# A change to a kernel

A Trainium2 kernel in raw Bass. Each change is traced through the code before it is run; then its result is given, and at the end why.

## The inputs

From the reference program:

~~~python
D_MODEL = 1024
BATCH = 1
SEQ = 256
DEPTH = 2
GRID_W = 64
WIN_H_MAX = 8
WIN_W = 16
COL_BLOCK = 16
COL_SLAB = 32
NA_HEADS = 8
NA_HEAD_DIM = 64
NA_WIDTH = NA_HEADS * NA_HEAD_DIM
GLA_HEADS = 4
GLA_DK = 64
GLA_DV = 128
GLA_QK_WIDTH = GLA_HEADS * GLA_DK
GLA_V_WIDTH = GLA_HEADS * GLA_DV
GLA_GATE_RANK = 16
GLA_TAU = 16.0
GLA_CHUNK = 64
MIX_WIDTH = NA_WIDTH + GLA_V_WIDTH
IN_SPLITS = (NA_WIDTH, NA_WIDTH, NA_WIDTH,
             GLA_QK_WIDTH, GLA_QK_WIDTH,
             GLA_V_WIDTH, GLA_V_WIDTH,
             GLA_GATE_RANK, GLA_GATE_RANK)
IN_WIDTH = sum(IN_SPLITS)
D_FF = 2816
EPS = 1e-6
NEG_INF = -1e30
D_MIX = D_MODEL
HEAD_DIM = 64
FOX_WIDTH = D_MIX // 4
DIL_WIDTH = D_MIX // 4
HGRN_WIDTH = D_MIX // 2
FOX_HEADS = FOX_WIDTH // HEAD_DIM
DIL_HEADS = DIL_WIDTH // HEAD_DIM
HGRN_EXPAND = 128
HGRN_HEADS = HGRN_WIDTH // HGRN_EXPAND
HGRN_VDIM = HGRN_WIDTH // HGRN_HEADS
HGRN_FDIM = HGRN_HEADS * HGRN_EXPAND
HGRN_CHUNK = 64
Q_BLOCK = 128
def setup_inputs(seed=0):
    out = dict(first_inputs(seed))
    for name, value in second_inputs(seed + 1).items():
        if name != "x":
            out[name + "_2"] = value
    return out
def setup_inputs(seed=0):
    import zlib
    import numpy as np
    out = dict(_drawn_inputs(seed))
    spreads = {}
    factors = {'ffn1_norm': 3.252,
     'na_gain': 2.78,
     'b_gate_f': 3.546,
     'b_gate_b': 3.711,
     'gla_gain': 5.325,
     'ffn2_norm': 5.462,
     'ffn1_norm_2': 4.959,
     'mix_norm_2': 3.894,
     'hgrn_lower_bounds_2': 33.114,
     'hgrn_out_norm_2': 27.297,
     'ffn2_norm_2': 5.774,
     'final_norm_2': 8.327}
    for name, (base, spread) in spreads.items():
        noise = np.random.default_rng([zlib.crc32(name.encode()), seed]).standard_normal(out[name].shape)
        drawn = base * np.exp(spread * noise) if base else spread * noise
        out[name] = jnp.asarray(drawn.astype(out[name].dtype))
    for name, factor in factors.items():
        out[name] = (out[name] * factor).astype(out[name].dtype)
    return out
~~~

## The kernel

This version passes the check below. Parts that the changes do not touch are left out, as marked.

~~~python
import numpy as np
import concourse.bass as bass
from concourse import mybir
from contextlib import ExitStack
F32 = mybir.dt.float32
F32R = mybir.dt.float32r
BF16 = mybir.dt.bfloat16
I32 = mybir.dt.int32
U8 = mybir.dt.uint8
ALU = mybir.AluOpType
ACT = mybir.ActivationFunctionType
AX = mybir.AxisListType
P = 128
T = 256
D = 1024
KC = D // P
FF = 2816
GROUPS = FF // 256
LAYERS = 2
UNIT = 2048
# ... lines 21 to 26 left out
MIX = [MIX1, MIX2]
TOKEN_MAJOR = {"gv0", "gv1", "nv0", "nv1", "hi0", "hi1", "fv", "dv"}
STEPS = ["diag", 32, 16, 8, 4, 2, 1, 64, 128]
MASKED = [32, 16, 8, 4, 2, 1, 64]
SPAN_AFTER = [{i + 3: i for i in range(9)}, {i + 4: i for i in range(9)}]
# ... lines 32 to 39 stand in the diff
def col_source(b, name):
    if b == 0:
        base = {"nq": 0, "nk": 512, "nv": 1024, "gq": 1536, "gk": 1792, "gv": 2048, "gr": 2560}
    else:
        base = {"fq": 0, "fk": 256, "fv": 512, "dq": 772, "dk": 1028, "dv": 1284,
# ... lines 45 to 47 left out
OUT_PAIRS = [2, 3, 0, 1]
def build(nc, stream0, stream1, stream2, xt, params, final_gain, code_w, gate_w, forget_w, rpb,
          lower, positions, forget_bias, c_square, c_level, c_col, c_att, c_freq, c_sel, c_reset, out):
    ctx = ExitStack()
    with ctx:
        def sb(name, shape, dt=F32):
            return ctx.enter_context(nc.sbuf_tensor(name, shape, dt))
        def sem(name):
            return ctx.enter_context(nc.semaphore(name))
# ... lines 57 to 62 left out
        h_hi = sb("h_hi", [P, KC, T], F32R)
        h_lo = sb("h_lo", [P, KC, T], F32R)
        scratch = sb("scratch", [P, 2, 512])
        act_hi = sb("act_hi", [P, 2, T], F32R)
        act_lo = sb("act_lo", [P, 2, T], F32R)
        rs = sb("rs", [P, T])
        square = sb("square", [P, 2, P])
        ident, ones = square[:, 0, :], square[:, 1, :]
# ... lines 71 to 76 left out
        par = sb("par", [P, PN])
# ... lines 78 to 90 left out
        def part(at, *shape):
            n = 1
            for k in shape:
                n *= k
            names = "abcd"[:len(shape)]
            view = arena[:, at:at + n]
            if len(shape) == 1:
                return view
            return view.rearrange(f"p ({' '.join(names)}) -> p {' '.join(names)}",
# ... lines 100 to 105 stand in the diff
        dec = part(6144, 4, T)
        decay_A = part(7168, 2, 4, T)
        pT = part(9216, 2, 512)
        codes, cw = part(9216, T), part(9216 + T, KC, 32)
        qk1, qks1 = part(10240, 2, 2, T), part(11264, 2, 2, T)
        qk2, qks2 = part(10240, 2, 4, T), part(12288, 2, 4, T)
        gw = part(12288, 512)
# ... lines 113 to 116 left out
        fc = part(15360, 2, T)[0:4]
        sel = sb("sel", [4, 4])
        bank = [ctx.enter_context(nc.psum_tensor(f"bank{i}", [P, 512], F32)) for i in range(8)]
        PB, PD, PX = bank[0:2], bank[2:6], bank[6:8]
        consts_loaded, x_loaded, small_loaded, bias_loaded = sem("consts_loaded"), sem("x_loaded"), sem("small_loaded"), sem("bias_loaded")
        mask2_loaded = sem("mask2_loaded")
        raw_ready = [sem(f"raw_ready{s}") for s in range(3)]
# ... lines 124 to 130 stand in the diff
        evicted = sem("evicted")
        code_ready, code_copied, z_ready, z_copied = sem("code_ready"), sem("code_copied"), sem("z_ready"), sem("z_copied")
        logit_ready, softplus_ready = sem("logit_ready"), sem("softplus_ready")
        d_ready, e_ready, qks_ready, span_ready, span_copied = sem("d_ready"), sem("e_ready"), sem("qks_ready"), sem("span_ready"), sem("span_copied")
        o_ready, o_sq, o_ms, o_rs = sem("o_ready"), sem("o_sq"), sem("o_ms"), sem("o_rs")
        mix_ready, mixhi_ready, mixlo_ready = sem("mix_ready"), sem("mixhi_ready"), sem("mixlo_ready")
        score_ready, max_ready, exp_ready, p_ready = sem("score_ready"), sem("max_ready"), sem("exp_ready"), sem("p_ready")
        pt_ready, pt_copied, head_ready, head_copied = sem("pt_ready"), sem("pt_copied"), sem("head_ready"), sem("head_copied")
        nsq, nms, nrs = sem("nsq"), sem("nms"), sem("nrs")
        rot_ready, rot_done, lb_step, ang_ready, trig_ready = sem("rot_ready"), sem("rot_done"), sem("lb_step"), sem("ang_ready"), sem("trig_ready")
        const_set, stored, bias_masked = sem("const_set"), sem("stored"), sem("bias_masked")
        layer_par = sem("layer_par")
        gsilu, rg_done = sem("gsilu"), sem("rg_done")
        heads_done = sem("heads_done")
        span_seen, load_issued = sem("span_seen"), sem("load_issued")
        forget_ready, sig_ready = sem("forget_ready"), sem("sig_ready")
        def use(b, L, s, off):
            return b * LAYERS * SLOT_USES[0][s] + L * SLOT_USES[b][s] + off
# ... lines 149 to 156 stand in the diff
            return 6 * b + 3 * L + j
        def unit_no(b, L, i):
            return b * LAYERS * len(MIX1) + L * len(MIX[b]) + i
        def ffn_no(b, L, j, g):
# ... lines 161 to 166 stand in the diff
            def load(s, n):
                place, unit = sp.snap(n % RAW), sp.snap(n)
                sp.wait_ge(lo_done[s], n + 1)
                sp.sem_inc(load_issued, 1)
                sp.wait_ge(raw_ready[s], 16 * n + 16)
                sp.sem_inc(load_issued, 1)
# ... lines 173 to 185 stand in the diff
                    for i in range(len(MIX[b]) + UNITS_OUT):
                        load(*mix_use(b, L, i))
                    ffn(b, L, 1)
            sp.wait_ge(x_ready, 4 * 14 + 4)
            sp.dma_start(out, x[:, :, :]).then_inc(stored, 16)
            sp.wait_ge(stored, 16)
# ... lines 192 to 236 left out
        def _(pe):
            mm = nc.tensor.matmul
            def ready(s, n):
                pe.wait_ge(lo_done[s], n + RAW + 1)
            def column_unit(dst, s, token_major, first_norm=None):
                hi, lo = w_hi[s], w_lo[s]
                for c in range(2):
                    for k in range(KC):
                        if first_norm is not None and c == 0 and k % 2 == 0:
                            pe.wait_ge(hlo_ready, 4 * first_norm + k // 2 + 1)
                        o = dst[:, c * T:(c + 1) * T]
                        if token_major:
                            tok = slice(c * P, (c + 1) * P)
                            w = slice(k * 256, (k + 1) * 256)
                            trio = [(h_hi[:, k, tok], hi[:, w]), (h_hi[:, k, tok], lo[:, w]), (h_lo[:, k, tok], hi[:, w])]
                        else:
                            w = slice(k * 256 + c * P, k * 256 + (c + 1) * P)
                            trio = [(hi[:, w], h_hi[:, k, :]), (hi[:, w], h_lo[:, k, :]), (lo[:, w], h_hi[:, k, :])]
                        for j, (a, r) in enumerate(trio):
                            last = mm(o, a, r, start=(k == 0 and j == 0), stop=(k == KC - 1 and j == 2))
                return last
            def row_unit(s, chunks_hi, chunks_lo, final=False):
                for k in range(2):
                    for c in range(KC):
                        w = slice(k * D + c * P, k * D + (c + 1) * P)
                        o = PD[c // 2][:, (c % 2) * T:(c % 2 + 1) * T]
                        for j, (a, r) in enumerate(((w_hi[s], chunks_hi[:, k, :]), (w_hi[s], chunks_lo[:, k, :]), (w_lo[s], chunks_hi[:, k, :]))):
                            last = mm(o, a[:, w], r, start=False, stop=final and k == 1 and j == 2 and c % 2 == 1)
                return last
# ... lines 266 to 299 stand in the diff
                pe.wait_ge(qks_ready, base + 1)
                if t >= 1:
                    pe.wait_ge(span_copied, base)
                src = (qk1, qk2)[b] if kind == "diag" else (qks1, qks2)[b]
                for j in range(2):
                    if b == 1 and kind == 128 and j == 1:
                        continue
                    for hd in range(4):
# ... lines 308 to 311 left out
                        tt = 1 - j if kind == 128 else j
                        o, at = (hd % 2, 2 * j + hd // 2) if b == 0 else (j, hd)
                        last = mm(PD[o][:, at * P:(at + 1) * P], src[rows, 1, ch, j * P:(j + 1) * P],
                                  src[rows, 0, ch, tt * P:(tt + 1) * P], start=True, stop=True)
                last.then_inc(span_ready, 1)
            def recurrence_out(b, L):
                pe.wait_ge(span_copied, len(STEPS) * (layer_no(b, L) + 1))
                for hd in range(4):
# ... lines 320 to 322 left out
                    if b == 0:
                        mm(o[:, at:at + T], v0, decay_A[:, 0, hd, :], start=True, stop=False)
                        last = mm(o[:, at:at + T], v1, decay_A[:, 1, hd, :], start=False, stop=True)
                    else:
                        mm(o[:, at:at + P], v0, decay_A[:, 0, hd, 0:P], start=True, stop=True)
                        mm(o[:, at + P:at + T], v0, decay_A[:, 0, hd, P:T], start=True, stop=False)
                        last = mm(o[:, at + P:at + T], v1, decay_A[:, 1, hd, P:T], start=False, stop=True)
                last.then_inc(o_ready, 1)
            def recurrence_norm(b, L):
                pe.wait_ge(max_ready, 8 * layer_no(b, L) + 8)
                pe.wait_ge(o_sq, layer_no(b, L) + 1)
                for i in range(2):
                    last = mm(PX[i][:, :], ones, dec[:, 2 * i:2 * i + 2, :], start=True, stop=True)
                last.then_inc(o_ms, 1)
            def scores(b, L, i):
# ... lines 338 to 346 left out
                for e in range(2):
# ... lines 348 to 350 left out
                    last = mm(o[:, 0:T], aq[rows, hp, q], ak[rows, hp, :], start=True, stop=not fox)
                    if fox:
                        hd = 2 * hp + e
                        mm(o[:, 0:T], sel[:, hd:hd + 1].to_broadcast((4, P)), fc[:, 1, :], start=False, stop=False)
                        last = mm(o[:, 0:T], fc[:, 0, q], sel[:, hd:hd + 1].to_broadcast((4, T)), start=False, stop=True)
                last.then_inc(score_ready, 1)
            def transposes(b, L, i):
# ... lines 358 to 361 left out
                for n in range(4):
                    last = nc.tensor.transpose(PD[2][:, n * P:(n + 1) * P], scratch[:, i % 2, n * P:(n + 1) * P], ident)
                last.then_inc(pt_ready, 1)
            def heads(b, L, i):
# ... lines 366 to 370 left out
                for e in range(2):
                    for kt in range(2):
                        last = mm(PD[3][64 * e:64 * e + 64, 0:P], av[:, kt, hp * P + 64 * e:hp * P + 64 * e + 64],
                                  pT[:, i % 2, (2 * e + kt) * P:(2 * e + kt + 1) * P], start=(kt == 0), stop=(kt == 1))
                last.then_inc(head_ready, 1)
            def mixing(b, L):
                nn = norm_no(b, L, 1)
                mean_square(nn)
# ... lines 379 to 385 stand in the diff
                for i, name in enumerate(MIX[b]):
                    s, n = mix_use(b, L, i)
                    ready(s, n)
                    if i >= 2:
                        pe.wait_ge(evicted, unit_no(b, L, i) - 1)
                    column_unit(PB[i % 2], s, name in TOKEN_MAJOR, split_no(b, L, 1) if i == 0 else None).then_inc(used[s], 1)
                    if b == 0 and i == 0:
                        pe.wait_ge(code_copied, L + 1)
                        for c in range(4):
                            last = mm(PD[c // 2][:, (c % 2) * T:(c % 2 + 1) * T], gw[0:32, c * P:(c + 1) * P], codes[0:32, :],
                                      start=True, stop=True)
                        last.then_inc(z_ready, 1)
# ... lines 398 to 408 left out
                    elif b == 1 and i == ROTATE_AFTER:
                        transposes(b, L, 2)
                        pe.wait_ge(max_ready, 8 * layer_no(b, L) + 3)
# ... lines 412 to 424 left out
                if b == 0:
                    pe.wait_ge(nsq, L + 1)
                    for c in range(4):
                        last = mm(PX[0][:, 0:T], ones, dec[:, c, :], start=(c == 0), stop=(c == 3))
                    last.then_inc(nms, 1)
                for i, pair in enumerate(OUT_PAIRS):
                    pe.wait_ge(mixlo_ready, 4 * layer_no(b, L) + i + 1)
# ... lines 432 to 435 left out
                    row_unit(s, h_hi[:, 2 * pair:2 * pair + 2, :], h_lo[:, 2 * pair:2 * pair + 2, :], final=i == 3).then_inc(used[s], 1)
            for s in range(3):
                pe.sem_inc(used[s], 1)
            pe.wait_ge(const_set, 2)
            pe.wait_ge(consts_loaded, 16 * N_CONSTS)
            for b in range(2):
# ... lines 442 to 445 left out
                mean_square(norm_no(b, LAYERS, 0))
        @block.scalar
        def _(act):
            fn = nc.scalar.activation
            def split(s, n):
# ... lines 451 to 465 stand in the diff
                act.drain()
# ... lines 467 to 490 stand in the diff
                name = MIX[b][i]
                slot, n = mix_use(b, L, i)
                act.wait_ge(used[slot], n + 2)
                src = PB[i % 2][:, :]
                kind, half = name[:2], int(name[2]) if len(name) > 2 else 0
                two = src.rearrange("p (c t) -> p c t", c=2)
                pair, cols = slice(2 * half, 2 * half + 2), slice(256 * half, 256 * half + 256)
                scale = 0.125 if kind in ("nq", "gq", "fq", "dq") else 1.0
                if kind == "nq":
                    for c in range(2):
                        dst = aq[:, 2 * half + c, :]
                        rev = bass.AP(tensor=dst.tensor, offset=dst.offset + 63, ap=[dst.ap[0], [64, 4], [-1, 64]])
                        ins = fn(rev, src[:, c * T:(c + 1) * T].rearrange("p (r c) -> p r c", c=64), ACT.Copy, scale=scale)
                    ins.then_inc(evicted, 1)
# ... lines 505 to 507 left out
                if kind == "hg":
                    fn(rg[:, pair, :], two, ACT.Exp, scale=-1.0).then_inc(evicted, 1)
# ... lines 510 to 515 left out
                fn(dst, two, ACT.Copy, scale=scale).then_inc(evicted, 1)
# ... lines 517 to 521 left out
            def softplus(t, z, no):
# ... lines 523 to 527 left out
                fn(t, t, ACT.Ln, bias=1.0).then_inc(softplus_ready, 1)
            def span_exp(b, L, t):
                act.wait_ge(d_ready, (len(STEPS) - 1) * layer_no(b, L) + t)
                fn(dec[:, :, :], dec[:, :, :], ACT.Exp, scale=(1 / 16, 1.0)[b]).then_inc(e_ready, 1)
            def recurrence_squares(b, L):
                act.wait_ge(o_ready, layer_no(b, L) + 1)
                for i in range(2):
                    ins = fn(dec[:, 2 * i:2 * i + 2, :].rearrange("p a b -> p (a b)"), PD[i][:, :], ACT.Square)
                ins.then_inc(o_sq, 1)
            def recurrence_rs(b, L):
                act.wait_ge(o_ms, layer_no(b, L) + 1)
                for i in range(2):
                    fn(cum[:, 2 * i:2 * i + 2, :].rearrange("p a b -> p (a b)"), PX[i][:, :], ACT.Ln, bias=eps[:, :], scale=1.0 / P)
                act.drain()
                fn(cum[:, :, :], cum[:, :, :], ACT.Exp, scale=-0.5).then_inc(o_rs, 1)
            def mixing(b, L):
# ... lines 544 to 552 stand in the diff
                else:
                    softplus(scratch[0:4, 0, 0:T], fc[:, 0, :], LAYERS + 2 * L)
                def softmax(i):
                    no = 8 * lno + i
                    act.wait_ge(max_ready, no + 1)
                    for e in range(2):
                        fn(scratch[:, i % 2, e * T:(e + 1) * T], scratch[:, i % 2, e * T:(e + 1) * T], ACT.Exp,
                           bias=stat[:, i % 2, e:e + 1], accum_out=stat[:, i % 2, 2 + e:3 + e])
                    act.drain().then_inc(exp_ready, 1)
                def copy_pt(i):
# ... lines 563 to 566 left out
                    fn(pT[:, i % 2, :], PD[2][:, :], ACT.Copy).then_inc(pt_copied, 1)
                def copy_head(i):
# ... lines 569 to 572 left out
                    if b == 0:
                        rev = bass.AP(tensor=dst.tensor, offset=dst.offset + 63, ap=[dst.ap[0], [64, 2], [-1, 64]])
                        fn(rev, PD[3][:, 0:P].rearrange("p (r c) -> p r c", c=64), ACT.Copy).then_inc(head_copied, 1)
                    else:
                        fn(dst, PD[3][:, 0:P], ACT.Copy).then_inc(head_copied, 1)
                def split_mixed(k):
                    act.wait_ge(mix_ready, 4 * lno + k + 1)
                    pair = OUT_PAIRS[k]
                    fn(h_hi[:, 2 * pair:2 * pair + 2, :], h[:, 2 * pair:2 * pair + 2, :], ACT.Copy).then_inc(mixhi_ready, 1)
                for i in range(nunits):
                    evict(b, L, i)
                    split(*mix_use(b, L, i + 3))
                    if b == 0 and i == 0:
                        softplus(qks1.rearrange("p a b t -> p (a b) t"), dec[:, :, :], L)
                    if b == 1 and i == 1:
                        softplus(dec[:, :, :], qk2[:, 1, :, :], LAYERS + 2 * L + 1)
                        act.wait_ge(gsilu, L + 1)
                        fn(qk2[:, 1, :, :], qk2[:, 1, :, :], ACT.Exp)
                        fn(qks2[:, 0, :, :], qks2[:, 0, :, :], ACT.Exp)
                        act.drain()
                        fn(qks2[:, 0, :, :], qks2[:, 0, :, :], ACT.Ln, bias=1.0).then_inc(rg_done, 1)
# ... lines 594 to 622 left out
                    split_mixed(k)
                if b == 0:
                    act.drain()
                    fn(dec[:, :, :], h[:, 0:4, :], ACT.Square).then_inc(nsq, 1)
                    act.wait_ge(nms, L + 1)
                    rsqrt(rs[:, :], PX[0][:, 0:T], 1.0 / 512).then_inc(nrs, 1)
# ... lines 629 to 634 stand in the diff
            act.wait_ge(lb_step, 1)
            fn(lbt[:, 0:2, :], lbt[:, 0:2, :], ACT.Exp).then_inc(lb_step, 1)
            act.wait_ge(lb_step, 3)
            fn(lb_all[:, :, 0, :], lb_all[:, :, 0, :], ACT.Ln, scale=2.0 ** 40)
            fn(lb_all[:, :, 1, :], lb_all[:, :, 2, :], ACT.Ln).then_inc(lb_step, 1)
# ... lines 640 to 646 left out
        def _(dve):
            v = nc.vector
            tt, ts, stt = v.tensor_tensor, v.tensor_scalar, v.scalar_tensor_tensor
            def wide(ap, *shape):
                return ap.to_broadcast(shape)
            def split(s, n):
# ... lines 653 to 660 stand in the diff
                    ins = stt(h[:, k, :], x[:, k, :], gain(col, k), rs[:, :], ALU.mult, ALU.mult)
                    if k % 2:
                        ins.then_inc(h_ready, 1)
                for k in range(4):
                    dve.wait_ge(hhi_ready, 4 * sn + k + 1)
                    two = slice(2 * k, 2 * k + 2)
                    tt(h_lo[:, two, :], h[:, two, :], h_hi[:, two, :].bitcast(F32), ALU.subtract).then_inc(hlo_ready, 1)
            def update(s, n, scale):
                dve.wait_ge(used[s], n + 2)
                for k in range(4):
                    two = x[:, 2 * k:2 * k + 2, :].rearrange("p a b -> p (a b)")
# ... lines 672 to 705 stand in the diff
            def less(dst, a, r):
                shape = tuple(dst.shape)
                a = a if tuple(a.shape) == shape else wide(a, *shape)
                r = r if tuple(r.shape) == shape else wide(r, *shape)
                return tt(dst, a, r, ALU.subtract)
            def chunk(ap, c):
                return ap[:, :, 64 * c:64 * c + 64]
            def span_decay(b, L, t):
# ... lines 714 to 717 left out
                if m <= 32:
# ... lines 719 to 721 left out
                    ins = less(halves(fk, m)[0], ref, lo)
                    if b == 0:
                        lo, up = halves(bx, m)
                        ref = up[:, :, 0:1]
                        less(halves(fq, m)[0], ref, lo)
                        ins = less(halves(fk, m)[1], up, ref)
                elif m == 64:
                    for a in range(2):
                        v.tensor_copy(chunk(fq, 2 * a + 1), chunk(fx, 2 * a + 1))
                        ins = less(chunk(fk, 2 * a), ft[:, :, 2 * a:2 * a + 1], chunk(fx, 2 * a))
                        if b == 0:
                            less(chunk(fq, 2 * a), bt[:, :, 2 * a:2 * a + 1], chunk(bx, 2 * a))
                            ins = v.tensor_copy(chunk(fk, 2 * a + 1), chunk(bx, 2 * a + 1))
                else:
                    def add(dst, a, r):
# ... lines 737 to 822 left out
            def hgrn_gates(L):
# ... lines 824 to 835 left out
                tt(mn, mn, mx, ALU.subtract).then_inc(gsilu, 1)
# ... lines 837 to 842 left out
            def recurrence_out(b, L):
                lno = layer_no(b, L)
# ... lines 845 to 850 left out
                dve.wait_ge(o_rs, lno + 1)
# ... lines 852 to 855 left out
                for k in range(2):
                    tt(h[:, 4 + 2 * k:6 + 2 * k, :], h[:, 4 + 2 * k:6 + 2 * k, :], rg[:, 2 * k:2 * k + 2, :], ALU.mult)\
                        .then_inc(mix_ready, 1)
            def mixed_lo(lno, k):
                dve.wait_ge(mixhi_ready, 4 * lno + k + 1)
                two = slice(2 * OUT_PAIRS[k], 2 * OUT_PAIRS[k] + 2)
                tt(h_lo[:, two, :], h[:, two, :], h_hi[:, two, :].bitcast(F32), ALU.subtract).then_inc(mixlo_ready, 1)
# ... lines 863 to 871 stand in the diff
                        y, t = (aq, ak)[i][:, 2:4, :], scratch[:, 1, :].rearrange("p (c t) -> p c t", c=2)
                        tt(t, PX[i][:, :].rearrange("p (c t) -> p c t", c=2), wide(cos_sin[:, 1:2, :], P, 2, T), ALU.mult)
                        tt(y, y, wide(cos_sin[:, 0:1, :], P, 2, T), ALU.mult)
                        dve.drain()
                        tt(y, y, t, ALU.add).then_inc(rot_done, 1)
                        dve.drain()
                def masked(i):
# ... lines 879 to 893 left out
                    ts(stat[:, i % 2, 0:2], stat[:, i % 2, 4:6], -1.0, None, ALU.mult).then_inc(max_ready, 1)
                def normalise(i):
                    no = 8 * lno + i
                    dve.wait_ge(exp_ready, no + 1)
                    v.reciprocal(stat[:, i % 2, 2:4], stat[:, i % 2, 2:4])
                    dve.drain()
                    for e in range(2):
                        sc = scratch[:, i % 2, e * T:(e + 1) * T]
                        ins = ts(sc, sc, stat[:, i % 2, 2 + e:3 + e], None, ALU.mult)
                    ins.then_inc(p_ready, 1)
                if b == 1:
                    forget_sums(L)
                for i in range(nunits):
                    split(*mix_use(b, L, i + 3))
                    if b == 0 and i == 0:
                        gates(b, L)
                    if b == 1 and i == 1:
                        hgrn_gates(L)
                    if b == 1 and i == 3:
                        dve.wait_ge(sig_ready, 2 * L + 3)
                        tt(qk2[:, 0, :, :], qk2[:, 0, :, :], sig_tmp[1], ALU.mult)
# ... lines 915 to 945 left out
                if b == 0:
                    dve.wait_ge(nrs, L + 1)
                    for k in range(2):
                        for c in range(2 * k, 2 * k + 2):
                            ins = stt(h[:, c, :], h[:, c, :], gain("ogain", c), rs[:, :], ALU.mult, ALU.mult)
                        ins.then_inc(mix_ready, 1)
                else:
                    dve.wait_ge(head_copied, 8 * lno + 8)
                    dve.sem_inc(mix_ready, 2)
                mixed_lo(lno, 2)
# ... lines 956 to 961 stand in the diff
                dve.sem_inc(raw_ready[s], 16)
            dve.sem_inc(a_ready, 1)
            dve.sem_inc(heads_done, 1)
            dve.wait_ge(consts_loaded, 16 * N_CONSTS)
            v.tensor_copy(level[:, :, :, :].rearrange("p a b c -> p (a b c)"), part(0, 2 * len(MASKED) * P).bitcast(I32))
            posf, ang, turns = scratch[:, 0, T:2 * T], scratch[:, 1, 0:T], scratch[:, 1, T:2 * T]
# ... lines 968 to 986 left out
            for i, a in enumerate((posf, ang)):
                ins = ts(cos_sin[:, i, :], a, PI_IN, -PI_IN, ALU.min, ALU.max)
# ... lines 989 to 991 left out
            tt(lbt[:, 0:2, :], lb[:, :, :], wide(lbt[:, 2:3, :], P, 2, 4), ALU.subtract).then_inc(lb_step, 1)
# ... lines 993 to 1007 left out
            ts(lb_all[:, :, 0, :], lb[:, :, :], 1e-30, None, ALU.max).then_inc(lb_step, 1)
# ... lines 1009 to 1012 left out
            dve.sem_inc(x_ready, 4)
            for b in range(2):
                with dve.Fori(0, LAYERS) as L:
                    v.tensor_copy(par[:, :], par_all[:, bass.ds(layer_no(b, L), 1), :].rearrange("p a n -> p (a n)"))
                    if b == 1:
                        v.tensor_copy(lbs[:, :, :].rearrange("p a b -> p (a b)"),
                                      lb_all[:, bass.ds(L, 1), :, :].rearrange("p a b c -> p (a b c)"))
                    dve.drain()
                    ffn(b, L, 0)
                    mixing(b, L)
                    ffn(b, L, 1)
                nn = norm_no(b, LAYERS, 0)
                dve.wait_ge(rs_ready, nn + 1)
                for k in range(KC):
                    ins = stt(x[:, k, :], x[:, k, :], fgain[:, b, k:k + 1], rs[:, :], ALU.mult, ALU.mult)
                    if k % 2:
                        ins.then_inc(x_ready, 1)
# ... lines 1030 to 1033 left out
PI_IN = float(np.nextafter(np.float32(np.pi), np.float32(0)))
# ... lines 1035 to 1075 left out
def column_layout(w, c, n=256):
    return w[:, c:c + n].reshape(KC, P, n).transpose(1, 0, 2)
def weight_streams(i):
    out = [[], [], []]
    names = [("ffn1_wg", "ffn1_wu", "ffn1_wd", "w_in", "w_out", "ffn2_wg", "ffn2_wu", "ffn2_wd"),
             ("ffn1_w_gate_2", "ffn1_w_up_2", "ffn1_w_down_2", "w_in_2", "w_out_2",
              "ffn2_w_gate_2", "ffn2_w_up_2", "ffn2_w_down_2")]
    for b in range(2):
# ... lines 1084 to 1094 stand in the diff
            for n, pair in enumerate(OUT_PAIRS):
                out[MIX_SLOTS[b][len(MIX[b]) + n]].append(w_out[L][256 * pair:256 * pair + 256].reshape(2, P, D).transpose(1, 0, 2).reshape(P, UNIT))
            ffn(g2, u2, d2)
    return [np.stack(o) for o in out]
def kernel(**inputs):
# ... lines 1100 to 1110 left out
        for L in range(LAYERS):
# ... lines 1112 to 1137 left out
~~~

## The check

Each version is built for the chip and then run in the instruction-level simulator with its race detector on. The run must end, and the outputs must be finite and agree with the reference within bounds. A version can fail by a data race, a semaphore race, a deadlock, NaN or inf, wrong values, a read of memory that it has not written, or a refusal by the build. The simulator fills memory that was never written with NaN and refuses most reads of bytes that still belong to an earlier tile.

## Change 1, to the kernel above

~~~diff
--- before.py
+++ after.py
@@ -32,8 +32,8 @@
 ITEM_AFTER = [{4: 0, 5: 1, 6: 2, 7: 3, 8: 4, 9: 5, 10: 6, 11: 7}, {6: 0, 7: 1, 8: 2, 10: 3, 11: 4, 12: 5, 13: 6}]
 ROTATE_AFTER = 9
 UNITS_OUT = 4
-FFN_USES = [GROUPS + 1, GROUPS, GROUPS - 1]
-MIX_SLOTS = [[(i + 1) % 3 for i in range(16)], [(i + 1) % 3 for i in range(17)] + [1]]
+FFN_USES = [GROUPS, GROUPS, GROUPS]
+MIX_SLOTS = [[(i + 1) % 3 for i in range(14)] + [1, 0], [(i + 1) % 3 for i in range(18)]]
 SLOT_USES = [[2 * FFN_USES[s] + m.count(s) for s in range(3)] for m in MIX_SLOTS]
 PCOLS = {"ffn1": (0, 8), "mix": (8, 8), "ffn2": (16, 8), "ogain": (24, 4), "rgain": (28, 4), "bias": (32, 4)}
 PN = 36
@@ -100,6 +100,7 @@
                                   **{names[i]: shape[i] for i in range(1, len(shape))})
         aq, ak = part(0, 4, T), part(1024, 4, T)
         av = part(2048, 2, 512)
+        gate_e = part(0, 512)
         rv = part(3072, 2, 512)
         rg = part(4096, 4, T)
         cum = part(5120, 4, T)
@@ -124,7 +125,7 @@
         hi_done = [sem(f"hi_done{s}") for s in range(3)]
         lo_done = [sem(f"lo_done{s}") for s in range(3)]
         used = [sem(f"used{s}") for s in range(3)]
-        eg_ready = sem("eg_ready")
+        gate_ready, eg_ready = sem("gate_ready"), sem("eg_ready")
         a_ready, ahi_ready, alo_ready = sem("a_ready"), sem("ahi_ready"), sem("alo_ready")
         x_ready, sq_ready, ms_ready = sem("x_ready"), sem("sq_ready"), sem("ms_ready")
         rs_ready, h_ready, hhi_ready, hlo_ready = sem("rs_ready"), sem("h_ready"), sem("hhi_ready"), sem("hlo_ready")
@@ -149,8 +150,15 @@
         def mix_use(b, L, i):
             s = MIX_SLOTS[b][i]
             return s, use(b, L, s, FFN_USES[s] + MIX_SLOTS[b][:i].count(s))
-        def ffn_use(b, L, j, s, g):
-            return use(b, L, s, g + (SLOT_USES[b][s] - FFN_USES[s] if j else 0))
+        def ffn_use(b, L, j, kind, g):
+            first, last = isinstance(g, int) and g == 0, isinstance(g, int) and g == GROUPS - 1
+            if kind == "gate":
+                s, off = (1, 0) if first else (0, g - 1)
+            elif kind == "up":
+                s, off = (2, 0) if first else (1, g)
+            else:
+                s, off = (0, GROUPS - 1) if last else (2, g + 1)
+            return s, use(b, L, s, off + (SLOT_USES[b][s] - FFN_USES[s] if j else 0))
         def norm_no(b, L, j):
             return 7 * b + 3 * L + j
         def split_no(b, L, j):
@@ -161,6 +169,8 @@
             return (4 * b + 2 * L + j) * GROUPS + g
         def layer_no(b, L):
             return 2 * b + L
+        def gain(col, k):
+            return par[:, PCOLS[col][0] + k:PCOLS[col][0] + k + 1]
         block = ctx.enter_context(nc.Block())
         @block.sync
         def _(sp):
@@ -173,13 +183,16 @@
                 sp.dma_start(raw[s][:, bass.ds(place, 1), :], streams[s][bass.ds(unit, 1), :, :].rearrange("a p n -> p a n"))\
                     .then_inc(raw_ready[s], 16)
             def ffn(b, L, j):
-                for s in range(2):
-                    load(s, ffn_use(b, L, j, s, 0))
-                with sp.Fori(1, GROUPS) as g:
-                    for s in range(2):
-                        load(s, ffn_use(b, L, j, s, g))
-                    load(2, ffn_use(b, L, j, 2, g - 1))
-                load(0, ffn_use(b, L, j, 0, GROUPS))
+                def group(g):
+                    load(*ffn_use(b, L, j, "gate", g))
+                    load(*ffn_use(b, L, j, "up", g))
+                    load(*ffn_use(b, L, j, "down", g - 1))
+                load(*ffn_use(b, L, j, "gate", 0))
+                load(*ffn_use(b, L, j, "up", 0))
+                group(1)
+                with sp.Fori(2, GROUPS) as g:
+                    group(g)
+                load(*ffn_use(b, L, j, "down", GROUPS - 1))
             for b in range(2):
                 with sp.Fori(0, LAYERS) as L:
                     ffn(b, L, 0)
@@ -266,34 +279,41 @@
             def clear_accumulators():
                 for d in PD:
                     mm(d[:, :], zero[:, :], square[:, :, :].rearrange("p a b -> p (a b)").bitcast(BF16), start=True, stop=False)
-            def mean_square(nn):
+            def mean_square(nn, bank=PX[0]):
                 for k in range(KC):
                     if k % 2 == 0:
                         pe.wait_ge(sq_ready, 4 * nn + k // 2 + 1)
-                    last = mm(PX[0][:, 0:T], ones, h[:, k, :], start=(k == 0), stop=(k == KC - 1))
+                    last = mm(bank[:, 0:T], ones, h[:, k, :], start=(k == 0), stop=(k == KC - 1))
                 last.then_inc(ms_ready, 1)
             def ffn(b, L, j):
                 nn = norm_no(b, L, 2 * j)
-                mean_square(nn)
-                clear_accumulators()
-                n = ffn_use(b, L, j, 0, 0)
-                ready(0, n)
-                column_unit(PB[0], 0, False, split_no(b, L, 2 * j)).then_inc(used[0], 1)
-                ready(1, ffn_use(b, L, j, 1, 0))
-                column_unit(PB[1], 1, False).then_inc(used[1], 1)
-                def down(g, s=2, n=None, final=False):
-                    n = ffn_use(b, L, j, 2, g) if n is None else n
+                def up(banks, g):
+                    s, n = ffn_use(b, L, j, "up", g)
+                    ready(s, n)
+                    column_unit(banks[1], s, False).then_inc(used[s], 1)
+                def gate(banks, g, first_norm=None):
+                    s, n = ffn_use(b, L, j, "gate", g)
+                    ready(s, n)
+                    column_unit(banks[0], s, False, first_norm).then_inc(used[s], 1)
+                def down(g, final=False):
                     pe.wait_ge(alo_ready, ffn_no(b, L, j, g) + 1)
+                    s, n = ffn_use(b, L, j, "down", g)
                     ready(s, n)
                     row_unit(s, act_hi, act_lo, final).then_inc(used[s], 1)
-                with pe.Fori(1, GROUPS) as g:
+                gate(PX, 0, split_no(b, L, 2 * j))
+                mean_square(nn, PD[0])
+                up(PX, 0)
+                gate(PB, 1)
+                up(PB, 1)
+                pe.wait_ge(rs_ready, nn + 1)
+                clear_accumulators()
+                down(0)
+                with pe.Fori(2, GROUPS) as g:
                     pe.wait_ge(a_ready, ffn_no(b, L, j, g) + 1)
-                    ready(0, ffn_use(b, L, j, 0, g))
-                    column_unit(PB[0], 0, False).then_inc(used[0], 1)
-                    ready(1, ffn_use(b, L, j, 1, g))
-                    column_unit(PB[1], 1, False).then_inc(used[1], 1)
+                    gate(PB, g)
+                    up(PB, g)
                     down(g - 1)
-                down(GROUPS - 1, 0, ffn_use(b, L, j, 0, GROUPS), final=True)
+                down(GROUPS - 1, final=True)
             def span_step(b, L, t):
                 kind = STEPS[t]
                 base = len(STEPS) * layer_no(b, L) + t
@@ -379,7 +399,7 @@
                 width = (32, 4)[b]
                 w = (cw, fw)[b]
                 pe.wait_ge(small_loaded, 32 * (layer_no(b, L) + 1))
-                pe.wait_ge(h_ready, 4 * split_no(b, L, 1) + 4)
+                pe.wait_ge(h_ready, 4 * layer_no(b, L) + 4)
                 for k in range(KC):
                     last = mm(PX[1][0:width, 0:T], w[:, k, :], h[:, k, :], start=(k == 0), stop=(k == KC - 1))
                 last.then_inc(code_ready, 1)
@@ -451,15 +471,15 @@
                 act.wait_ge(raw_ready[s], 16 * n + 32)
                 act.wait_ge(used[s], n + 1)
                 fn(w_hi[s][:, :], raw[s][:, bass.ds(n % RAW, 1), :].rearrange("p a n -> p (a n)"), ACT.Copy).then_inc(hi_done[s], 1)
-            def norm(nn, sn=None):
+            def norm(nn, mixing_no=None):
                 for k in range(4):
                     act.wait_ge(x_ready, 4 * nn + k + 1)
                     fn(h[:, 2 * k:2 * k + 2, :], x[:, 2 * k:2 * k + 2, :], ACT.Square).then_inc(sq_ready, 1)
                 act.wait_ge(ms_ready, nn + 1)
                 rsqrt(rs[:, :], PX[0][:, 0:T], 1.0 / D).then_inc(rs_ready, 1)
-                if sn is not None:
+                if mixing_no is not None:
                     for k in range(4):
-                        act.wait_ge(h_ready, 4 * sn + k + 1)
+                        act.wait_ge(h_ready, 4 * mixing_no + k + 1)
                         fn(h_hi[:, 2 * k:2 * k + 2, :], h[:, 2 * k:2 * k + 2, :], ACT.Copy).then_inc(hhi_ready, 1)
             def rsqrt(dst, src, scale):
                 fn(dst, src, ACT.Ln, bias=eps[:, :], scale=scale)
@@ -467,24 +487,39 @@
                 return fn(dst, dst, ACT.Exp, scale=-0.5)
             def ffn(b, L, j):
                 nn = norm_no(b, L, 2 * j)
-                for s in range(2):
-                    split(s, ffn_use(b, L, j, s, 0))
-                norm(nn, split_no(b, L, 2 * j))
+                if j == 0:
+                    split(*ffn_use(b, L, j, "gate", 0))
+                for k in range(4):
+                    act.wait_ge(x_ready, 4 * nn + k + 1)
+                    for c in range(2 * k, 2 * k + 2):
+                        ins = fn(h_hi[:, c, :], x[:, c, :], ACT.Copy, scale=gain(("ffn1", "ffn2")[j], c))
+                    ins.then_inc(hhi_ready, 1)
+                for k in range(4):
+                    fn(h[:, 2 * k:2 * k + 2, :], x[:, 2 * k:2 * k + 2, :], ACT.Square).then_inc(sq_ready, 1)
+                if j == 0:
+                    split(*ffn_use(b, L, j, "up", 0))
+                act.wait_ge(ms_ready, nn + 1)
+                rsqrt(rs[:, :], PD[0][:, 0:T], 1.0 / D).then_inc(rs_ready, 1)
                 def gate_exp(g):
-                    act.wait_ge(used[0], ffn_use(b, L, j, 0, g) + 2)
+                    act.wait_ge(gate_ready, ffn_no(b, L, j, g) + 1)
                     act.wait_ge(a_ready, ffn_no(b, L, j, g) + 1)
-                    fn(scratch[:, 0, :], PB[0][:, :], ACT.Exp, scale=-1.0).then_inc(eg_ready, 1)
+                    fn(gate_e, scratch[:, 0, :], ACT.Exp, scale=-1.0).then_inc(eg_ready, 1)
                 def gated_hi(g):
                     act.wait_ge(a_ready, ffn_no(b, L, j, g) + 2)
-                    act.wait_ge(used[2], ffn_use(b, L, j, 2, g) + 1)
+                    if not (isinstance(g, int) and g == 0):
+                        s, n = ffn_use(b, L, j, "down", g - 1)
+                        act.wait_ge(used[s], n + 2)
                     fn(act_hi[:, :, :].rearrange("p a b -> p (a b)"), scratch[:, 1, :], ACT.Copy).then_inc(ahi_ready, 1)
-                with act.Fori(1, GROUPS) as g:
-                    split(0, ffn_use(b, L, j, 0, g))
+                def group(g):
+                    split(*ffn_use(b, L, j, "gate", g))
                     gate_exp(g - 1)
-                    split(1, ffn_use(b, L, j, 1, g))
+                    split(*ffn_use(b, L, j, "up", g))
                     gated_hi(g - 1)
-                    split(2, ffn_use(b, L, j, 2, g - 1))
-                split(0, ffn_use(b, L, j, 0, GROUPS))
+                    split(*ffn_use(b, L, j, "down", g - 1))
+                group(1)
+                with act.Fori(2, GROUPS) as g:
+                    group(g)
+                split(*ffn_use(b, L, j, "down", GROUPS - 1))
                 gate_exp(GROUPS - 1)
                 gated_hi(GROUPS - 1)
             def evict(b, L, i):
@@ -544,9 +579,10 @@
                 lno = layer_no(b, L)
                 nn = norm_no(b, L, 1)
                 nunits = len(MIX[b])
-                for i in range(3):
+                for i in range(2):
                     split(*mix_use(b, L, i))
-                norm(nn, split_no(b, L, 1))
+                norm(nn, lno)
+                split(*mix_use(b, L, 2))
                 act.wait_ge(code_ready, lno + 1)
                 if b == 0:
                     fn(codes[0:32, :], PX[1][0:32, 0:T], ACT.Copy).then_inc(code_copied, 1)
@@ -629,6 +665,8 @@
                 for k in range(2, 4):
                     split_mixed(k)
                 split(*mix_use(b, L, nunits + 3))
+                split(*ffn_use(b, L, 1, "gate", 0))
+                split(*ffn_use(b, L, 1, "up", 0))
             act.wait_ge(ang_ready, 1)
             fn(cos_sin[:, :, :], cos_sin[:, :, :], ACT.Sin).then_inc(trig_ready, 1)
             act.add_instruction(mybir.InstLoadActFuncSet(name=nc.get_next_instruction_name(), act_func_set_id=EXP_LN_SET, ins=[], outs=[]))
@@ -653,8 +691,6 @@
                 dve.wait_ge(hi_done[s], n + 1)
                 tt(w_lo[s][:, :], raw[s][:, bass.ds(n % RAW, 1), :].rearrange("p a n -> p (a n)"), w_hi[s][:, :].bitcast(F32),
                    ALU.subtract).then_inc(lo_done[s], 1)
-            def gain(col, k):
-                return par[:, PCOLS[col][0] + k:PCOLS[col][0] + k + 1]
             def norm(nn, sn, col):
                 dve.wait_ge(rs_ready, nn + 1)
                 for k in range(KC):
@@ -672,34 +708,58 @@
                     stt(two, PD[k][:, :], scale, two, ALU.mult, ALU.add).then_inc(x_ready, 1)
             def ffn(b, L, j):
                 nn = norm_no(b, L, 2 * j)
-                for s in range(2):
-                    split(s, ffn_use(b, L, j, s, 0))
-                norm(nn, split_no(b, L, 2 * j), ("ffn1", "ffn2")[j])
-                def gated(g):
+                if j == 0:
+                    split(*ffn_use(b, L, j, "gate", 0))
+                for k in range(4):
+                    dve.wait_ge(hhi_ready, 4 * split_no(b, L, 2 * j) + k + 1)
+                    for c in range(2 * k, 2 * k + 2):
+                        ins = stt(h_lo[:, c, :], x[:, c, :], gain(("ffn1", "ffn2")[j], c), h_hi[:, c, :].bitcast(F32),
+                                  ALU.mult, ALU.subtract)
+                    ins.then_inc(hlo_ready, 1)
+                if j == 0:
+                    split(*ffn_use(b, L, j, "up", 0))
+                def two(ap):
+                    return ap.rearrange("p (c t) -> p c t", c=2)
+                rs2 = wide(rs[:, None, :], P, 2, T)
+                def scaled_gate(banks, g):
+                    s, n = ffn_use(b, L, j, "gate", g)
+                    dve.wait_ge(used[s], n + 2)
+                    tt(two(scratch[:, 0, :]), two(banks[0][:, :]), rs2, ALU.mult).then_inc(gate_ready, 1)
+                def gated(banks, g):
                     dve.wait_ge(eg_ready, ffn_no(b, L, j, g) + 1)
-                    e = scratch[:, 0, :]
-                    ts(e, e, 1.0, None, ALU.add)
+                    ts(gate_e, gate_e, 1.0, None, ALU.add)
+                    tt(two(scratch[:, 0, :]), two(scratch[:, 0, :]), rs2, ALU.mult)
                     dve.drain()
-                    v.reciprocal(e, e)
+                    v.reciprocal(gate_e, gate_e)
                     dve.drain()
-                    tt(e, e, PB[0][:, :], ALU.mult)
+                    tt(gate_e, gate_e, scratch[:, 0, :], ALU.mult)
                     dve.drain()
-                    dve.wait_ge(used[1], ffn_use(b, L, j, 1, g) + 2)
-                    tt(scratch[:, 1, :], e, PB[1][:, :], ALU.mult).then_inc(a_ready, 1)
+                    s, n = ffn_use(b, L, j, "up", g)
+                    dve.wait_ge(used[s], n + 2)
+                    tt(scratch[:, 1, :], gate_e, banks[1][:, :], ALU.mult).then_inc(a_ready, 1)
                 def gated_lo(g):
                     dve.wait_ge(ahi_ready, ffn_no(b, L, j, g) + 1)
                     tt(act_lo[:, :, :].rearrange("p a b -> p (a b)"), scratch[:, 1, :],
                        act_hi[:, :, :].rearrange("p a b -> p (a b)").bitcast(F32), ALU.subtract).then_inc(alo_ready, 1)
-                with dve.Fori(1, GROUPS) as g:
-                    split(0, ffn_use(b, L, j, 0, g))
-                    gated(g - 1)
-                    split(1, ffn_use(b, L, j, 1, g))
+                def group(banks, g):
+                    scaled_gate(banks, g - 1)
+                    split(*ffn_use(b, L, j, "gate", g))
+                    gated(banks, g - 1)
+                    split(*ffn_use(b, L, j, "up", g))
                     gated_lo(g - 1)
-                    split(2, ffn_use(b, L, j, 2, g - 1))
-                split(0, ffn_use(b, L, j, 0, GROUPS))
-                gated(GROUPS - 1)
+                    split(*ffn_use(b, L, j, "down", g - 1))
+                dve.wait_ge(rs_ready, nn + 1)
+                group(PX, 1)
+                with dve.Fori(2, GROUPS) as g:
+                    group(PB, g)
+                scaled_gate(PB, GROUPS - 1)
+                split(*ffn_use(b, L, j, "down", GROUPS - 1))
+                gated(PB, GROUPS - 1)
                 gated_lo(GROUPS - 1)
-                update(0, ffn_use(b, L, j, 0, GROUPS), 0.5)
+                if j == 0:
+                    for i in range(2):
+                        split(*mix_use(b, L, i))
+                update(*ffn_use(b, L, j, "down", GROUPS - 1), 0.5)
             def halves(ap, m):
                 w = ap.rearrange("p c (n two m) -> p (c n) two m", two=2, m=m)
                 return w[:, :, 0, :], w[:, :, 1, :]
@@ -863,9 +923,8 @@
             def mixing(b, L):
                 lno = layer_no(b, L)
                 nunits = len(MIX[b])
-                for i in range(3):
-                    split(*mix_use(b, L, i))
                 norm(norm_no(b, L, 1), split_no(b, L, 1), "mix")
+                split(*mix_use(b, L, 2))
                 def rotate(L):
                     for i in range(2):
                         dve.wait_ge(rot_ready, 2 * L + i + 1)
@@ -956,6 +1015,8 @@
                 mixed_lo(lno, 3)
                 dve.drain().then_inc(heads_done, 1)
                 split(*mix_use(b, L, nunits + 3))
+                split(*ffn_use(b, L, 1, "gate", 0))
+                split(*ffn_use(b, L, 1, "up", 0))
                 update(*mix_use(b, L, nunits + 3), 1.0)
             for s in range(3):
                 dve.sem_inc(lo_done[s], RAW)
@@ -1084,11 +1145,16 @@
         g1, u1, d1, w_in, w_out, g2, u2, d2 = (i[k] for k in names[b])
         for L in range(LAYERS):
             def ffn(g, u, d):
-                for n in range(GROUPS):
-                    out[0].append(column_layout(g[L], 256 * n).reshape(P, UNIT))
-                    out[1].append(column_layout(u[L], 256 * n).reshape(P, UNIT))
-                    out[2 if n < GROUPS - 1 else 0].append(
-                        d[L][256 * n:256 * n + 256].reshape(2, P, D).transpose(1, 0, 2).reshape(P, UNIT))
+                def gate_up(n, gate_slot, up_slot):
+                    out[gate_slot].append(column_layout(g[L], 256 * n).reshape(P, UNIT))
+                    out[up_slot].append(column_layout(u[L], 256 * n).reshape(P, UNIT))
+                def down(n, slot):
+                    out[slot].append(d[L][256 * n:256 * n + 256].reshape(2, P, D).transpose(1, 0, 2).reshape(P, UNIT))
+                gate_up(0, 1, 2)
+                for n in range(1, GROUPS):
+                    gate_up(n, 0, 1)
+                    down(n - 1, 2)
+                down(GROUPS - 1, 0)
             ffn(g1, u1, d1)
             for n, name in enumerate(MIX[b]):
                 out[MIX_SLOTS[b][n]].append(column_layout(w_in[L], col_source(b, name)).reshape(P, UNIT))
~~~

### Trace

1. The hunks in order.
   - Constants: FFN_USES becomes [11, 11, 11]; MIX_SLOTS changes its tails.
   - New arena view `gate_e = part(0, 512)`, over the bytes of `aq`; new semaphore `gate_ready`.
   - `ffn_use` now returns slot and use number, with slots rotated for group 0 and the last down.
   - `gain` moves out of the vector block to a scope that every engine sees.
   - SP: new load order. PE: `mean_square` may target PD[0], and group 0 goes to PX before the norm is known. The code projection's `h_ready` count is rebased.
   - ACT: `norm` loses its FFN use; the FFN writes `h_hi` from `x` with `scale=gain(...)`, squares into `h`, and takes rsqrt from PD[0]; `gate_exp` reads scratch into `gate_e`. Some splits move.
   - DVE: `h_lo` from `x`, `gain` and `h_hi`; `scaled_gate`; a new `gated`; moved splits.
   - Host: streams packed in the new order.

2. Do the slot counts agree? Gate takes slot 1 use 0, then slot 0 uses 0..9. Up takes slot 2 use 0, then slot 1 uses 1..10. Down takes slot 2 uses 1..10, then slot 0 use 10. That is 11 per slot, matching FFN_USES. Inside the loops g runs 2..10 and `down` gets g-1 at most 9, so the integer tests that fail on loop values pick the right branch. The host appends gate 0 to stream 1, up 0 to stream 2, then gate to 0, up to 1, down to 2, and the last down to 0. The numbering closes.

3. MIX_SLOTS: block 0 has 16 entries ending 2 (i=13), 1, 0; block 1 has 18, and i=17 gives 0. Both end on slot 0, so the next FFN's gate 0 on slot 1 and up 0 on slot 2 can be split before the last mix update. ACT and DVE both issue those two after `split(*mix_use(b, L, nunits + 3))`, in the same order. Slot 0's last matmul does not need them first, so no wait cycle is formed there.

4. PE group 0 in PX: can it overwrite live data? `gate(PX, 0, first_norm)` waits `hlo_ready`, which follows `hhi_ready`, which follows `x_ready` of this norm. Earlier printed PX reads (nms, o_ms and the final norm's rsqrt among them) precede that update. `mean_square(nn, PD[0])` comes after PE has waited for all four `hlo_ready` counts, so the DVE update's PD reads are over. Before `clear_accumulators`, PE waits `rs_ready` at nn + 1, which ACT raises after reading PD[0]. Banks close.

5. PB reuse: `a_ready` starts at 1, and PE at g=2 waits base+3, reached after gated(0) and gated(1). gated(1) is the last reader of PB for group 1. At g=10 the wait is base+11, after gated(9). This closes.

6. scratch and `gate_e`: `scaled_gate` raises `gate_ready`; ACT waits for it, and for `a_ready` at base+g+1, so gated(g-1) has finished with `gate_e`. DVE waits `eg_ready` before rescaling scratch[:, 0], so ACT's read is over. Drains separate the dependent DVE steps. The product is gate·rs·rs·up/(1+exp(-gate·rs)), the intended SiLU value. `act_hi` is guarded for g ≥ 1 by `used[s]` of down g-1 at n + 2; for g=0 the earlier FFN's last down precedes the update behind `x_ready`. Whether a left-out DMA uses arena 0..511 during the FFN cannot be seen.

7. Operand legality of `fn(h_hi[:, c, :], x[:, c, :], ACT.Copy, scale=gain(...))`: the Trainium skill's ScalarE page gives scale as an immediate or a per-partition pointer operand. A [128, 1] slice of `par` is such an operand, in SBUF. Nothing printed refuses it.

8. Moved read: who writes `par` before ACT reads it? The only printed writer is DVE, at the head of each layer: `v.tensor_copy(par[:, :], par_all[...])`, then for b=1 the `lbs` copy, then `dve.drain()`. The drain carries no `then_inc`. It orders the DVE's own later instructions. Before the change these FFN gains were used by DVE's `norm`, on the engine that had just drained.

9. What does ACT wait for before its first read of `par`? Its `ffn(b, L, 0)` first issues `split(*ffn_use(b, L, j, "gate", 0))`. That waits `raw_ready[s]`, from SP's DMA, and `used[s]`, from PE. It then waits `x_ready` at 4*nn + k + 1 and issues the copy with gain.
   - b=0, L=0: nn = 0, so the counts are 1..4. They come from `dve.sem_inc(x_ready, 4)`, which stands before the layer loop and so before the `par` copy.
   - b=0, L=1: nn = 3, counts 13..16. They come from the previous layer's second FFN `update`, again before the next `par` copy.
   - b=1, L=0: nn = 7, counts 29..32. They come from the final-norm multiplies after the b=0 loop, also before the copy.

   Every count ACT needs is reached before the instruction that writes `par`.

10. Could another path order them? SP's load for raw slot n waits `lo_done[s]` at n + 1, which is split n-RAW, already past. PE's `used[s]` at n + 1 belongs to an earlier use. PE's gate 0 waits for `hlo_ready`, itself downstream of ACT's read. DVE's own gate-0 split comes after the copy, but ACT's half of that split waits for nothing from it. `layer_par` exists as a name, yet no increment stands on the printed copy or drain. The left-out span 640 to 646 lies between ACT's setup and the DVE block, and a wait there could not be met by an increment that the printed DVE copy does not make. No line closes the question.

11. Consequence: DVE's write of `par` columns 0..35 and ACT's scale read of columns 0..7 are unordered at each layer. The Trainium skill's overview says engines run in parallel and synchronise only through semaphores. At layer 0 the read may meet unwritten bytes; at later layers it may meet the previous layer's gains. The second FFN of a layer is safe, because its `x_ready` follows the copy in DVE order.

12. Remaining places: the code projection's `h_ready` at 4*layer_no+4 agrees with `norm(nn, lno)`, since DVE now raises `h_ready` four times per mixing norm only. ACT and DVE place mix splits 0 and 1 in different functions, but ACT's wait only for raw data and PE, so no cycle appears.

13. Weighing: the counts, banks and arithmetic hold. The one open fault is the cross-engine read of `par` in the first FFN of every layer, with no semaphore between copy and read on any schedule. Uninitialised or stale values are a possible symptom, but the unordered pair itself is certain, so the race detector is expected to report it first.

Verdict before the run: it fails with a data race (chance of passing: 6 in 100).

### Result

The version failed with a data race.

~~~text
RaceCondition: Single-core race (core 0)
WRITE(par) without proper synchronization with prior op READ(par) which is Activation instruction #6, but this WRITE is only synchronized with Activation instructions through #4.
Prior Instruction I-6060 : ACT Activation wait:S[x_ready]>=R[Activation_tmp_6057] out=[dt.float32r@h_hi_set:[[2048, 128], [1, 256]]] in=[dt.float32@x_set:[[2048, 128], [1, 256]], 0, dt.float32@par_set:[[36, 128], [1, 1]], 0] func=ActivationFunctionType.Copy 
Current Instruction I-7654 : DVE TensorCopy out=[dt.float32@par_set:[[36, 128], [1, 36]]] in=[dt.float32@par_all_set:R[DVE_tmp_7659][[144, 128], [1, 36]]] 
~~~

## Trying a fix

Steps 8 to 10 found this. WRITE(par), DVE I-7654, copies 36 columns; prior READ(par), ACT I-6060 (#6), takes the gain, having waited only on `x_ready`; the write is ordered only through #4. ACT must wait, by layer, for the copy's completion.

~~~diff
--- before.py
+++ after.py
@@ -127,4 +127,5 @@
         used = [sem(f"used{s}") for s in range(3)]
         gate_ready, eg_ready = sem("gate_ready"), sem("eg_ready")
+        par_ready = sem("par_ready")
         a_ready, ahi_ready, alo_ready = sem("a_ready"), sem("ahi_ready"), sem("alo_ready")
         x_ready, sq_ready, ms_ready = sem("x_ready"), sem("sq_ready"), sem("ms_ready")
@@ -490,4 +491,5 @@
                 if j == 0:
                     split(*ffn_use(b, L, j, "gate", 0))
+                act.wait_ge(par_ready, layer_no(b, L) + 1)
                 for k in range(4):
                     act.wait_ge(x_ready, 4 * nn + k + 1)
@@ -1075,5 +1077,6 @@
             for b in range(2):
                 with dve.Fori(0, LAYERS) as L:
-                    v.tensor_copy(par[:, :], par_all[:, bass.ds(layer_no(b, L), 1), :].rearrange("p a n -> p (a n)"))
+                    v.tensor_copy(par[:, :], par_all[:, bass.ds(layer_no(b, L), 1), :].rearrange("p a n -> p (a n)"))\
+                        .then_inc(par_ready, 1)
                     if b == 1:
                         v.tensor_copy(lbs[:, :, :].rearrange("p a b -> p (a b)"),
~~~

`par_ready` rises once per layer, to 1 through 4, matching `layer_no(b, L) + 1`. The next copy follows DVE's waits on `hhi_ready`, so ACT's earlier gain reads and its `par_ready` wait precede it. DVE needs nothing from the new FFN before copying, so no cycle forms. The remaining risk is a hidden second fault, chiefly arena columns 0 to 511 in left-out lines or the moved splits; the printed counts make passing the likelier outcome. Chance of passing: 79 in 100.

The patched version deadlocked.

~~~text
DeadlockException: Deadlock detected!
simulate(): machine quiescent with 7 timeline(s) still parked — deadlock:
  Core 0: ACT waits for PE, PE waits for ACT.
  The program has branches, so an instruction said to be still to come may never run.
  Core 0: ACT is stuck at I-6590 (Activation, kernel.py:474): used1 (Sem115) is 16 and must be >= 17. PE I-1447 (Matmult, kernel.py:270) adds 1 on each pass of its loop, and PE is stuck in that loop at I-2832; 23 more instructions would add to it.
  Core 0: PE is stuck at I-2832 (EventSemaphore, just before kernel.py:394): pt_copied (Sem154) is 6 and must be >= 7. ACT I-6439 (Activation, kernel.py:605) adds 1 on each pass of its loop, and ACT is stuck in that loop at I-6590; 15 more instructions would add to it.
[cut]
~~~

### A second try, on top of the first

The race is gone; a deadlock that it hid now shows, from the block 0 tail `[1, 0]` in `MIX_SLOTS`. It gives both unit 12 and unit 14 slot 1. With `FFN_USES` 11, unit 14 is use 16, so ACT's split needs `used1` at 17. PE has added 11 FFN uses, units 0, 3, 6, 9, and the initial 1: 16. The missing increment is unit 12's. ACT issues split 14 right after eviction 11, before it raises `pt_copied` from 6 to 7, which PE, at I-2832, needs before any output unit. Issued there, split 14 must reuse a slot last used by unit 11, so slot 0. Unit 15 may take slot 0 too: its split stands after all split_mixed calls. Slots 1 and 2 stay free for the next FFN. Block 1 keeps distance three. The message is cut.

~~~diff
--- before.py
+++ after.py
@@ -34,5 +34,5 @@
 UNITS_OUT = 4
 FFN_USES = [GROUPS, GROUPS, GROUPS]
-MIX_SLOTS = [[(i + 1) % 3 for i in range(14)] + [1, 0], [(i + 1) % 3 for i in range(18)]]
+MIX_SLOTS = [[(i + 1) % 3 for i in range(15)] + [0], [(i + 1) % 3 for i in range(18)]]
 SLOT_USES = [[2 * FFN_USES[s] + m.count(s) for s in range(3)] for m in MIX_SLOTS]
 PCOLS = {"ffn1": (0, 8), "mix": (8, 8), "ffn2": (16, 8), "ogain": (24, 4), "rgain": (28, 4), "bias": (32, 4)}
~~~

Split 14 now waits for unit 11 on slot 0, which `evict` has already awaited. Split 15 waits for unit 14, whose mixed halves both engines have issued by then, so PE can finish it. `SLOT_USES`, `mix_use` and the host packing all derive from the same list, giving counts 6, 5, 5. Back-to-back loads on slot 0 keep their raw waits. What remains is a later fault in the untested second FFN or block 1, which the printed waits make less likely. Chance of passing: 82 in 100.

The patched version passed the check.

The run confirms both repairs together, though not on a chip; with `par_ready` alone the program deadlocked. The patch cures the race and the slot cycle and keeps the change's early FFN splits. Split 15 now waits for unit 14 on slot 0, where the change had it wait for unit 11. The wait on `par_ready` before the second FFN is redundant, its count being already met. In the last forecast "giving counts 6, 5, 5" fits block 0's mixing uses; `SLOT_USES[0]` is 28, 27, 27.

## Why change 1 failed

The rule comes from the Trainium skill's overview: engines run in parallel and synchronise only through semaphores. The bare `dve.drain()` orders DVE's own later instructions, which sufficed while DVE itself read the FFN norm gains. That the race was met in the first layer is likely; its message names no layer. A chip would be harmed: ACT could use unwritten or previous-layer gains.

The second fault has its own rule. A split issued early in an in-order engine's stream may reuse a slot only if the slot's previous use can finish without anything that the same engine issues later. The tail chosen for block 0 broke this. Under the old rotation every mixing split in the loop reused the slot of three units before, and `evict(b, L, i)` had already waited for that unit.

The trace in hindsight. The trace's forecast was right, and for the real cause of the first failure. Steps 8 to 10 decided it. Recounting `7 * b + 3 * L + j` gives nn = 0, 3 and 7, so step 9's counts stand. Steps 8 to 11 hold, but step 13 is false where it calls the read of `par` the one open fault: the first try's run then showed a deadlock. Step 10 rested partly on lines 640 to 646, and the reported race bears out that no left-out line ordered the pair. Step 6 left a DMA into the arena open; the patched version's pass shows no fault from one. The trace closed the slot totals in step 2 and looked at the last unit in step 3, but did not test the in-loop `split(*mix_use(b, L, i + 3))` of block 0 at i = 11. The first try's forecast, at 79 in 100, named the moved splits as a risk but not this one; the race had been reported first and had hidden it.

To carry over. When a change moves a read of per-layer parameters to another engine, check that some semaphore is raised after that layer's copy and awaited by the new reader; a drain without an increment, or a count raised before the copy, does not order them. When it also reassigns slots, check for each early split which earlier use must release the slot, and whether that use needs anything that the same engine issues later; matching totals do not show this.
